# A change to a kernel

A Trainium2 kernel in raw Bass. Each change is traced through the code before it is run; then its result is given, and at the end why.

## The inputs

From the reference program:

~~~python
D_MODEL = 1024
BATCH = 1
SEQ = 512
DEPTH = 1
N_META = 16
SSM_WIDTH = D_MODEL // 2
SSM_GROUP = 16
SSM_GROUPS = SSM_WIDTH // SSM_GROUP
SSM_STATE = 64
MLSTM_WIDTH = D_MODEL // 2
MLSTM_HEADS = 4
MLSTM_HEAD_DIM = MLSTM_WIDTH // MLSTM_HEADS
MLSTM_CHUNK = 64
QK_CONV = 4
FFN_DIM = 2816
FFN_CONV = 3
NORM_EPS = 1e-6
PAD_LOG_INPUT_GATE = -1e4
IN_WIDTHS = (SSM_WIDTH, MLSTM_WIDTH, MLSTM_WIDTH, MLSTM_WIDTH, MLSTM_WIDTH, MLSTM_HEADS, MLSTM_HEADS, D_MODEL, D_MODEL)
IN_SPLITS = tuple(int(s) for s in np.cumsum(IN_WIDTHS)[:-1])
N_IN = int(sum(IN_WIDTHS))
HEAD_DIM = 64
N_HEADS = D_MODEL // HEAD_DIM
N_MOBA = N_HEADS // 4
N_FOX = (N_HEADS - N_MOBA) // 2
N_DIL = N_HEADS - N_MOBA - N_FOX
N_ALIBI = N_MOBA + N_DIL
MOBA_BLOCK = 256
MOBA_TOPK = 3
MOBA_QCHUNK = 32
FOX_QBLOCK = 128
DIL_PAIRS = ((128, 1), (512, 4), (2048, 16))
DIL_BLOCK = 128
D_FF = 4 * D_MODEL
QKV_COLS = 3 * D_MODEL
FOX_GATE_COLS = N_FOX * HEAD_DIM
W_MOBA = N_MOBA * HEAD_DIM
EPS = 1e-6
def setup_inputs(seed=0):
    out = dict(first_inputs(seed))
    for name, value in second_inputs(seed + 1).items():
        if name != "x":
            out[name + "_2"] = value
    return out
def setup_inputs(seed=0):
    import zlib
    import numpy as np
    out = dict(_drawn_inputs(seed))
    spreads = {}
    factors = {'g_mix_post': 3.292,
     'ssm_lambda_re': 8.0,
     'b_qk_conv': 4.444,
     'g_head_norm': 3.896,
     'g_ffn_pre': 3.214,
     'g_ffn_post': 4.757,
     'b_ffn_conv': 4.746,
     'attn_norm_2': 5.109,
     'b_forget_2': 3.489,
     'q_gain_2': 8.0,
     'k_gain_2': 8.0,
     'out_gain_2': 6.346,
     'mlp_norm_2': 4.356}
    for name, (base, spread) in spreads.items():
        noise = np.random.default_rng([zlib.crc32(name.encode()), seed]).standard_normal(out[name].shape)
        drawn = base * np.exp(spread * noise) if base else spread * noise
        out[name] = __import__('jax').numpy.asarray(drawn.astype(out[name].dtype))
    for name, factor in factors.items():
        out[name] = (out[name] * factor).astype(out[name].dtype)
    return out
~~~

## The kernel

This version passes the check below. Parts that the changes do not touch are left out, as marked.

~~~python
import math
from contextlib import contextmanager
import concourse.bass as bass
import numpy as np
from concourse import mybir
P = 128
D_MODEL = 1024
KT = D_MODEL // P
SEQ, META = 512, 16
T1 = SEQ + META
HALF = T1 // 2
SSM_W, SSM_GROUP, SSM_STATE = 512, 16, 64
PAIRS = SSM_W // SSM_GROUP // 2
CT = SSM_W // P
# ... lines 15 to 17 left out
HEADS1 = 4
FFN_TILES = 2816 // P
HEADS2, HD = 16, 64
N_MOBA, N_FOX = 4, 6
EPS = 1e-6
NEG = -1e30
LOOK = 2
RING = 4
PRE, POST = (0, 2, 4, 5), (1, 3)
GROUPS = ((0, 256), (256, 640), (640, 1024))
FOX_TILES = (2, 3, 4)
KA, KB = 5, 3
OB_BANK = (2, 6)
X_PARTS = (0, 1, 2, 4, 6, 8)
B_AFTER, GATE_AFTER, K_AFTER = (5, 6), 7, 10
C_AFTER = (8, 9)
# ... lines 34 to 40 stand in the diff
U_OUT = U_MERGE + KT
U_FFN = U_OUT + KT
FFN_CHUNKS = (8, 8, 6)
U_V2 = U_FFN + 2 * FFN_TILES + 3 * KT
U_F2 = U_V2 + KT
U_G0 = U_F2 + 1
U_QK2 = U_G0 + 1
U_OA = U_QK2 + 2 * KT + 2
U_OB = U_OA + KT
U_MLP = U_OB + KT // 2
MLP_CHUNKS = 4
UNITS = U_MLP + MLP_CHUNKS * 2 * KT
_COLS = [("g_mix_pre", 8), ("g_mix_post", 8), ("g_ffn_pre", 8), ("g_ffn_post", 8), ("b_qk", 8), ("w_qk", 32),
         ("g_head", 4), ("ssm_d", 4), ("attn_norm", 8), ("mlp_norm", 8), ("out_gain", 8), ("q_gain", 8),
         ("k_gain", 8), ("ffn_conv", 4 * FFN_TILES), ("lam_re", PAIRS), ("lam_im", PAIRS), ("log_dt", PAIRS),
         ("b_i", 1), ("b_f", 1), ("b_forget", 1)]
# ... lines 57 to 75 left out
    def do(self, ins, sem=None):
        sem = sem or self.steps
        ins.then_inc(sem, 1)
        self.n[sem.name] = self.n.get(sem.name, 0) + 1
        self.last = (sem, self.value(sem))
    def fence(self):
        if self.last is not None:
            self.eng.wait_ge(*self.last)
    @contextmanager
    def loop(self, trips, per_trip):
        before = dict(self.n)
# ... lines 87 to 91 left out
        for sem, k in per_trip.items():
# ... lines 93 to 100 left out
def build(nc, w_units, x_t, cols_in, consts_in, sel_in, ssm_b_in, ssm_c_in, alibi_in, dil_in, out):
# ... lines 102 to 109 left out
        at = place[0]
        place[0] += size
        return at
    def at(name, shape, where, dt=fp32):
        return nc.alloc_sbuf_tensor_at(name, [P] + shape, dt, offset=where)
# ... lines 115 to 119 left out
    hhi = fixed("h_hi", [KT, T1], f32r)
    hlo = fixed("h_lo", [KT, T1], f32r)
    Z2 = region(tile528)
    sq = [fixed(f"sq{j}", [T1]) for j in range(2)]
    acc = fixed("acc", [T1])
    rs = fixed("rs", [T1])
    consts = fixed("consts", [5, P])
    ident, ones, blk64, mask_st, mask_qk = (consts[:, j, :] for j in range(5))
    sel = fixed("sel", [4, P])
    cols = fixed("cols", [N_COLS])
    small = fixed("small", [500])
    rows = fixed("rows", [T1])
    Zu = region(4 * T1 * 4)
    Zv = region(5 * 512 * 4)
    R = region(16 * T1 * 4 + 3 * 4 * T1 * 4)
# ... lines 135 to 141 stand in the diff
    b_c = [at(f"b_step{j}", [2, PAIRS * 16], Z2 + 4096 + 2048 * j) for j in range(2)]
    kst = at("k_taps", [CT, P], Z2 + 6400)
    kblk = at("k_blk", [CT, 4, P], Z2 + 8512)
    ybhi = at("yb_hi", [HEADS1, T1], Z2, f32r)
    yblo = at("yb_lo", [HEADS1, T1], Z2 + 4 * T1 * 4, f32r)
    ysum = at("y_sum", [KT, T1], Z2)
    u = at("u", [CT, 4, CHUNKS], Zu)
    ya = at("y_a", [CT, T1], Zu)
    Wm = at("w_mlstm", [1360], Zu)
    num = at("num", [T1], Zu + 5440)
    b_pow = [at("b_pow0", [2, PAIRS * 32], Zv), at("b_pow1", [2, PAIRS * 32], Zv + 4096),
             at("b_pow2", [2, PAIRS * 32], Z2 + 12608), at("b_pow3", [2, PAIRS * 32], Z2 + 8512)]
    vs = at("v_tok", [5, 512], Zv)
    eye32 = at("eye32", [32], Zv + 8192)
    dmat = at("d_diag", [CT, 32], Zv + 8320)
    c_pow = at("c_pow", [2, PAIRS, STEP + 1, 32], R)
    bT = at("b_T", [2, CT, 4, P], R + 20480)
    ph = at("phase", [2, PAIRS, SEG], R + 36864)
# ... lines 160 to 168 stand in the diff
    fahi = at("ffn_hi", [KT, SEQ], R, f32r)
    falo = at("ffn_lo", [KT, SEQ], R + 16384, f32r)
    gp = [at(f"gate_pad{j}", [T1 + 2], R + 32768 + 2144 * j) for j in range(2)]
    cg = [at(f"gate_conv{j}", [SEQ], R + 37056 + 2048 * j) for j in range(2)]
    tup = [at(f"up{j}", [SEQ], R + 41152 + 2048 * j) for j in range(2)]
    ctmp = at("conv_tmp", [SEQ], R + 45312)
    V = at("v2_tok", [4, D_MODEL], R)
    sgf = at("fox_gate", [3, SEQ], R + 16384)
    qa = [at(f"q_aug{j}", [2, SEQ], R + 22528 + 8192 * j) for j in range(2)]
    ka = [at(f"k_aug{j}", [2, SEQ], R + 22528 + 4096 + 8192 * j) for j in range(2)]
    qr = [at(f"qk_raw{j}", [SEQ], R + 38912 + 2048 * j) for j in range(2)]
    Pb = [at(f"probs{j}", [3, SEQ], R + 43008 + 6144 * j) for j in range(2)]
    vT2 = [at(f"v2T{j}", [SEQ], R + 43008 + 2048 * j) for j in range(2)]
    qtmp = at("qk_tmp", [SEQ], R + 55296)
    yq = at("attn_out", [4, D_MODEL], Z2)
    dil = at("dil", [SEQ], Zu)
    ymoba = [at(f"y_moba{j}", [SEQ], Zv + 5120 + 2048 * j) for j in range(2)]
    ydhi = at("y_dil_hi", [KB, SEQ], R, f32r)
    ydlo = at("y_dil_lo", [KB, SEQ], R + 2048 * KB, f32r)
# ... lines 188 to 191 left out
    mahi = at("mlp_hi", [KT, SEQ], R, f32r)
    malo = at("mlp_lo", [KT, SEQ], R + 16384, f32r)
    sqm = [at(f"mlp_sq{j}", [SEQ], R + 16384 + 2048 * j) for j in range(KT)]
    rl = [at(f"relu{j}", [SEQ], R + 32768 + 2048 * j) for j in range(2)]
    r2 = [at(f"relu_sq{j}", [SEQ], R + 36864 + 2048 * j) for j in range(2)]
    ot = [at(f"out_tile{j}", [SEQ], R + 40960 + 2048 * j) for j in range(2)]
    PS = nc.alloc_psum_tensor("ps", [P, 8, 512], fp32)
    sems = {}
    def sem(name):
        if name not in sems:
            sems[name] = nc.alloc_semaphore(name)
        return sems[name]
# ... lines 204 to 209 left out
    def sm(name):
        j = PAIRS * SLOTS.index("ni" if name == "ai" else name)
        return small[:, j:j + PAIRS]
# ... lines 213 to 215 left out
    def col(name, j=0, n=1, p0=0, p1=P):
        return cols[p0:p1, COL[name] + j:COL[name] + j + n]
# ... lines 218 to 225 left out
    S_OFF = [0, 528, 928, 1200, 1344]
# ... lines 227 to 229 left out
    with block as block:
        @block.sync
        def _(sp):
            sp.dma_start(cols[:, :], cols_in).then_inc(sem("cols_in"), 16)
            for n in range(RING):
# ... lines 235 to 239 left out
                if n == 2:
                    sp.dma_start(c_c[0][:, :, :], ssm_c_in.rearrange("p (a b) -> p a b", a=2)).then_inc(sem("ssm_c_in"), 16)
# ... lines 242 to 258 left out
        def _(act):
# ... lines 260 to 269 left out
            def squares(norm, src, first_wait):
                for m in range(KT):
                    first_wait(m)
                    if m == 0:
                        act.wait_ge(sem("rs_ready"), norm)
                        A.do(dn.activation(acc[:, 0:src(0).shape[-1]], src(0), ACT.Square), sem("sq_ready"))
                    else:
                        if m >= 3:
                            act.wait_ge(sem("sq_added"), 6 * POST.index(norm) + m - 2)
                        A.do(dn.activation(sq[m % 2][:, 0:src(m).shape[-1]], src(m), ACT.Square), sem("sq_ready"))
            def tile_square(norm, m, src):
                if m == 0 and norm:
                    act.wait_ge(sem("rs_ready"), norm)
                if m >= 2:
                    act.wait_ge(sem("tile_summed"), (KT - 1) * PRE.index(norm) + m - 1)
                A.do(dn.activation(sq[m % 2][:, 0:src.shape[-1]], src, ACT.Square), sem("tile_sq"))
# ... lines 286 to 292 left out
            def step_sizes():
                A.do(dn.activation(sm("t"), col("log_dt", 0, PAIRS), ACT.Tanh, scale=1.0 / 16), sem("lam_act"))
            def phase_functions():
                act.wait_ge(sem("lam_dve"), 1)
                A.do(dn.activation(sm("s"), sm("f"), ACT.Sin, scale=0.5))
                A.do(dn.activation(sm("c"), sm("ca"), ACT.Sin))
                A.do(dn.activation(sm("th"), sm("rho"), ACT.Tanh, scale=0.5), sem("lam_act"))
# ... lines 300 to 302 left out
            for m in range(KT):
                if m in X_PARTS:
                    act.wait_ge(sem(f"x_in{X_PARTS.index(m)}"), 16)
                A.do(dn.activation(hhi[:, m, :], x[:, m, :], ACT.Identity, scale=col("g_mix_pre", m)), sem("h1_hi"))
# ... lines 307 to 311 left out
            def gate_rows():
                act.wait_ge(evacuated, U_GATES + 1)
                A.do(dn.activation(acc[0:4, :], acc[0:4, :], ACT.Identity, bias=col("b_f", 0, 1, 0, 4)), sem("gate_z"))
                act.wait_ge(sem("gate_abs"), 1)
                A.do(dn.activation(sq[1][0:4, :], sq[1][0:4, :], ACT.Exp))
                A.fence()
                A.do(dn.activation(sq[1][0:4, :], sq[1][0:4, :], ACT.Ln, bias=1.0), sem("gate_ln"))
            def chunk_tokens(t):
                act.wait_ge(sem("u_turned"), t + 1)
                A.do(dn.activation(u[:, t, :, :], PS[:, 4:8, 0:CHUNKS], ACT.Copy), sem("u_ready"))
            def b_expand(j):
                act.wait_ge(sem("b_step"), j + 1)
                if j == 0:
                    act.wait_ge(sem("zeros"), 5)
                for hf in range(2):
                    p, c = slice(64 * hf, 64 * hf + 64), slice(16 * hf, 16 * hf + 16)
                    A.do(dn.activation(b_pow[j][p, :, :].rearrange("p k (a b) -> p k a b", b=32)[:, :, :, c],
                                       b_c[j % 2][p, :, :].rearrange("p k (a b) -> p k a b", b=16), ACT.Copy),
                         sem("b_ready") if hf else None)
            def c_expand(j):
                act.wait_ge(sem("c_step"), j + 1)
                for hf in range(2):
# ... lines 334 to 353 stand in the diff
                    act.wait_ge(sem("ss_mm"), h)
                    act.wait_ge(sem("den_used"), h)
                A.do(dn.activation(two(sq[0][:, :]), PS[:, 4:6, 0:HALF], ACT.Copy))
                A.do(dn.activation(two(sq[1][:, :]), PS[:, 6:8, 0:HALF], ACT.Exp, scale=-2.0), sem("bc_done"))
                act.wait_ge(sem("r2c_ready"), 1)
                if h == 0:
                    act.wait_ge(sem("ya_lo"), CT)
                if h:
                    act.wait_ge(sem("nd_mm"), h)
                A.fence()
                for j in range(4):
                    A.do(dn.activation(Wm[:, S_OFF[j] + P:S_OFF[j] + S_LEN[j]], sq[0][:, P * (j + 1):T1], ACT.Exp,
                                       bias=r2c[:, 4 * j + h:4 * j + h + 1]))
                act.wait_ge(sem("diag_done"), 5 * (h + 1))
                for j in range(5):
                    k = min(P, S_LEN[j])
                    d = Wm[0:k, S_OFF[j]:S_OFF[j] + k]
                    A.do(dn.activation(d, d, ACT.Exp, bias=r2c[0:k, 4 * j + h:4 * j + h + 1]),
                         sem("w_ready") if j == 4 else None)
            def mlstm_num(h):
# ... lines 374 to 378 left out
                A.do(dn.activation(two(sq[0][:, :]), PS[:, 4:6, 0:HALF], ACT.Square), sem("numsq_ready"))
            def mlstm_out(h):
                act.wait_ge(sem("z_ready"), h + 1)
                A.do(dn.activation(sq[1][:, :], acc[:, :], ACT.Abs_reciprocal_sqrt), sem("sd_ready"))
                act.wait_ge(sem("yb_pre"), h + 1)
                A.do(dn.activation(ybhi[:, h, :], num[:, :], ACT.Copy), sem("yb_hi"))
            for n in range(U_GLU):
                split_hi(n + LOOK)
                if n == 0:
                    rsqrt(0, T1)
                    step_sizes()
                if n == 1:
                    phase_functions()
                if n == 2:
                    c_expand(0)
                    b_expand(0)
                if n == 3:
                    b_expand(1)
                if n == 4:
                    b_expand(2)
# ... lines 399 to 422 stand in the diff
                    A.do(dn.activation(r2c[0:16, 16:20], PS[0:16, 4, 16:20], ACT.Copy), sem("r2c_ready"))
                if n == K_AFTER:
                    act.wait_ge(sem("k_mm"), 1)
                    A.do(dn.activation(kst[:, :, :], PS[:, 4, :].rearrange("p (a b) -> p a b", a=CT), ACT.Copy), sem("k_out"))
                    act.wait_ge(sem("kz"), 1)
                    A.fence()
                    for s in range(STEP):
                        for g in range(4):
                            k = 32 * (STEP - s)
                            A.do(dn.activation(kblk[32 * s:32 * s + 32, :, g, 32 * s:P], kst[32 * g:32 * g + 32, :, 0:k],
                                               ACT.Copy), sem("k_ready") if g == 3 else None)
                if n in Y_AFTER:
                    t = Y_AFTER.index(n)
                    act.wait_ge(sem("y_mm"), t + 1)
                    A.do(dn.activation(ya[:, t, :].rearrange("p (c a b) -> p a b c", a=2, b=2),
                                       PS[:, 4:6, 0:2 * CHUNKS].rearrange("p a (b c) -> p a b c", b=2), ACT.Gelu_apprx_tanh),
                         sem("ya_ready"))
                if n in VT_AFTER:
                    j = VT_AFTER.index(n)
                    act.wait_ge(sem("vt_mm"), j + 1)
                    act.wait_ge(sem("vz"), 1)
                    A.do(dn.activation(vs[:, 0:4, P * j:P * j + P], PS[:, 6, :].rearrange("p (a b) -> p a b", a=4), ACT.Copy))
                    A.do(dn.activation(vs[0:16, 4, P * j:P * j + P], PS[0:16, 7, 0:P], ACT.Copy), sem("vs_ready"))
                if U_O <= n < U_GA:
                    j = n - U_O
                    act.wait_ge(evacuated, n + 1)
                    A.do(dn.activation(og[:, j, :], og[:, j, :], ACT.Sigmoid), sem("og_ready"))
# ... lines 450 to 453 left out
                if n >= U_GA - 1:
                    h, k = divmod(n - (U_GA - 1), 4)
                    if n >= U_GA:
                        act.wait_ge(evacuated, n + 1)
                        A.do(dn.activation(G[:, n - U_GA, :], G[:, n - U_GA, :], ACT.Sigmoid), sem("g_ready"))
                    if h < HEADS1:
                        (mlstm_weights, lambda h: None, mlstm_num, mlstm_out)[k](h)
            for n in range(U_GLU, U_MERGE):
                split_hi(n + LOOK)
            act.wait_ge(unit_done, U_MERGE)
            for m in range(CT):
                s = (U_GLU + m // 2) % 2
# ... lines 466 to 468 left out
                A.do(dn.activation(two(sq[m % 2][:, :]), view, ACT.Sigmoid), evacuated if m % 2 else sem("glu_sg"))
# ... lines 470 to 472 left out
            act.wait_ge(sem("s_mm"), HEADS1)
            act.dma_start(x[:, :, :], x_t.rearrange("p (a b) -> p a b", a=KT)).then_inc(sem("x_again"), 16)
            with A.loop(2, {hi_ready: 4, sem("mg_hi"): 4}) as i:
                for j in range(4):
                    split_hi(U_MERGE + j + LOOK, i * 4)
                    act.wait_ge(sem("mg_pre"), i * 4 + (j + 1))
                    A.do(dn.activation(hhi[:, bass.ds(i * 4 + j, 1), :].rearrange("p a b -> p (a b)"),
                                       sq[j % 2][:, :], ACT.Copy), sem("mg_hi"))
# ... lines 481 to 486 left out
            for m in range(KT):
                act.wait_ge(sem("x1_ready"), m + 1)
                A.do(dn.activation(hhi[:, m, :], x[:, m, :], ACT.Identity, scale=col("g_ffn_pre", m)), sem("h2_hi"))
# ... lines 490 to 523 left out
            for m in range(KT):
                act.wait_ge(sem("x2_ready"), m + 1)
                A.do(dn.activation(hhi[:, m, 0:SEQ], x[:, m, META:T1], ACT.Identity, scale=col("attn_norm", m)), sem("h3_hi"))
# ... lines 527 to 543 left out
            A.do(dn.activation(fox[0][0:N_FOX, :], fox[0][0:N_FOX, :], ACT.Identity,
                               bias=col("b_forget", 0, 1, 0, N_FOX)), sem("fox_z"))
# ... lines 546 to 548 left out
            A.do(dn.activation(fox[1][0:N_FOX, :], fox[1][0:N_FOX, :], ACT.Ln, bias=1.0), sem("fox_ln"))
            split_hi(U_G0 + LOOK)
            def qk_square(i, w):
# ... lines 552 to 554 left out
                A.do(dn.activation(sq[w][:, 0:SEQ], qr[w][:, :], ACT.Square), sem("qsq_ready"))
            def qk_rsqrt(i, w):
                act.wait_ge(sem("qms_ready"), 2 * i + w + 1)
                A.do(dn.activation((acc, rows)[w][:, 0:SEQ], sq[w][:, 0:SEQ], ACT.Abs_reciprocal_sqrt), sem("qrs_ready"))
            def exps(i, hh):
# ... lines 560 to 563 left out
                for t in range(4):
# ... lines 565 to 567 left out
                    A.do(dn.activation(Pb[hh][:, bank, c:c + w], PS[:, b + bank, c:c + w], ACT.Exp,
                                       bias=nm[:, 4 * hh + t:4 * hh + t + 1],
# ... lines 570 to 585 left out
            def moba_gain(m):
                act.wait_ge(sem("yt_mm"), m + 1)
                A.do(dn.activation(ymoba[m][:, :], PS[:, qk_unit(0, 1) % 2, :], ACT.Identity, scale=col("out_gain", m)),
                     sem("y_moba"))
            def y_hi(m):
# ... lines 591 to 594 left out
                src = sgf[:, m - FOX_TILES[0], :] if m in FOX_TILES else ymoba[m][:, :]
                A.do(dn.activation(hhi[:, m, 0:SEQ], src, ACT.Copy), sem("y2_hi"))
# ... lines 597 to 604 left out
            for j in range(3):
                act.wait_ge(evacuated, gate_unit(j) + 1)
                A.do(dn.activation(sgf[:, j, :], sgf[:, j, :], ACT.Sigmoid), sem("sgf_ready"))
# ... lines 608 to 655 left out
            for j in range(KB):
                act.wait_ge(sem("yt_mm"), KA + j + 1)
                A.do(dn.activation(ydhi[:, j, :], PS[:, 2 + j, :], ACT.Identity, scale=col("out_gain", KA + j)), sem("y2_hi"))
            for m in range(KT):
# ... lines 660 to 664 left out
                A.do(dn.activation(hhi[:, m, 0:SEQ], x[:, m, META:T1], ACT.Identity, scale=col("mlp_norm", m)), sem("h4_hi"))
# ... lines 666 to 693 left out
        def _(dve):
# ... lines 695 to 704 left out
            def tt(o, a, b, op, s=None):
                Dv.do(v.tensor_tensor(o, a, b, op), s)
# ... lines 707 to 713 left out
            def rstd(norm, n):
# ... lines 715 to 720 left out
                newton(rs[:, 0:n], acc[:, 0:n], sq[0][:, 0:n], rs[:, 0:n], sem("rs_ready"))
# ... lines 722 to 733 left out
            lr, li = col("lam_re", 0, PAIRS), col("lam_im", 0, PAIRS)
# ... lines 735 to 797 left out
            for m in range(KT):
                dve.wait_ge(sem("h1_hi"), m + 1)
                stt(hlo[:, m, :], x[:, m, :], col("g_mix_pre", m), f32(hhi[:, m, :]), M, S_, sem("h1_lo"))
# ... lines 801 to 807 left out
            for t in range(CT):
                ts(dmat[:, t, :], eye32[:, :], col("ssm_d", t), 0.0, M, A_, sem("d_ready"))
            def wide(name):
                return sm(name).unsqueeze(2).to_broadcast([P, PAIRS, 16])
            def b_step(j):
# ... lines 813 to 816 left out
                src, dst = b_c[(j + 1) % 2], b_c[j % 2]
                cr, ci = (wide("zr"), wide("zi")) if j == 0 else (wide("ar"), wide("ai"))
                sr, si = (src[:, k, :].rearrange("p (a b) -> p a b", b=16) for k in range(2))
# ... lines 820 to 828 left out
            def gate_rows():
                lf, ii = sq[1][0:4, :], sq[0][0:4, :]
                dve.wait_ge(sem("gate_z"), 1)
                stt(sq[1][0:4, :], acc[0:4, :], -1.0, acc[0:4, :], M, ALU.min, sem("gate_abs"))
                ts(ii, ii, col("b_i", 0, 1, 0, 4), None, A_)
                dve.wait_ge(sem("gate_ln"), 1)
                Dv.fence()
                stt(lf, acc[0:4, :], 0.0, lf, ALU.min, S_)
                Dv.fence()
                Dv.do(v.tensor_tensor_scan(acc[0:4, :], ones_row, lf, 0.0, M, A_))
                Dv.fence()
                tt(ii, ii, acc[0:4, :], S_)
                Dv.fence()
                Dv.do(v.tensor_tensor_scan(lf, zero_row, ii, NEG, A_, ALU.max))
                Dv.fence()
                tt(lf, lf, acc[0:4, :], A_)
                Dv.fence()
                ts(lf, lf, 0.0, None, ALU.max)
                Dv.fence()
                tt(rows[0:4, :], acc[0:4, :], lf, S_)
                Dv.do(v.tensor_copy(rows[32:36, :], lf), sem("rows_ready"))
            ones_row = ones[0:4, 0:1].to_broadcast([4, T1])
            zero_row = ident[0:4, 64:65].to_broadcast([4, T1])
            def rotate(t, sg, back):
                m0, m1, m2, m3 = (t_[:, :, :] for t_ in rot)
                pr, pi = (ph[:, k, 4 * t:4 * t + 4, :] for k in range(2))
                X = xst[t % 2]
                c0 = sg * SEG
                er, ei = (PS[:, 4:8, CHUNKS * k + c0:CHUNKS * k + c0 + SEG] for k in range(2))
                if back:
                    Dv.fence()
                    tt(m1, m0, pr, M)
                    tt(m3, m2, pi, M)
                    Dv.fence()
                    tt(X[:, 0, :, 1 + c0:1 + c0 + SEG], m1, m3, S_)
                    Dv.fence()
                    tt(m1, m0, pi, M)
                    tt(m3, m2, pr, M)
                    Dv.fence()
                    tt(X[:, 1, :, 1 + c0:1 + c0 + SEG], m1, m3, A_, sem("x_ready") if sg else None)
                    return
                if sg == 0:
# ... lines 871 to 880 stand in the diff
                tt(m0, er, pr, M)
                tt(m1, ei, pi, M)
                tt(m2, ei, pr, M)
                tt(m3, er, pi, M, sem("e_used") if sg else None)
                Dv.fence()
                tt(m0, m0, m1, A_)
                tt(m2, m2, m3, S_)
                Dv.fence()
                for g in range(4):
                    decay = sm("r4")[:, 4 * t + g:4 * t + g + 1].to_broadcast([P, SEG])
                    for k, w in ((0, rot[0]), (1, rot[2])):
                        start = X[:, k, g, SEG:SEG + 1] if sg else 0.0
                        Dv.do(v.tensor_tensor_scan(w[:, g, :], decay, w[:, g, :], start, M, A_))
            def mlstm_probs(h):
                dve.wait_ge(sem("w_ready"), h + 1)
                dve.wait_ge(sem("s_mm"), h + 1)
                sc = P ** -0.5
                stt(two(Wm[:, 0:T1]), PS[:, 6:8, 0:HALF], sc, two(Wm[:, 0:T1]), M, M)
                for j, (bank, c) in {1: (5, 0), 2: (4, 0), 3: (4, 272), 4: (4, 416)}.items():
                    k = min(P, S_LEN[j])
                    w = Wm[0:k, S_OFF[j]:S_OFF[j] + S_LEN[j]]
                    stt(w, PS[0:k, bank, c:c + S_LEN[j]], sc, w, M, M, sem("p_ready") if j == 4 else None)
            def mlstm_den(h):
                dve.wait_ge(sem("densq_ready"), h + 1)
                Dv.fence()
                tt(acc[:, :], acc[:, :], sq[1][:, :], ALU.max, sem("den_used"))
                Dv.fence()
                ts(acc[:, :], acc[:, :], EPS, 1e-36, M, A_)
            def mlstm_out(h):
# ... lines 910 to 913 left out
                newton(acc[:, :], sq[1][:, :], sq[0][:, :], acc[:, :])
# ... lines 915 to 919 left out
                stt(num[:, :], num[:, :], col("g_head", h), og[:, h, :], M, M, sem("yb_pre"))
                dve.wait_ge(sem("yb_hi"), h + 1)
                tt(yblo[:, h, :], num[:, :], f32(ybhi[:, h, :]), S_, sem("yb_lo"))
            for n in range(U_GLU):
# ... lines 924 to 926 left out
                if n - 1 in E_AFTER:
                    rotate(E_AFTER.index(n - 1), 0, True)
                if n - 2 in E_AFTER:
                    rotate(E_AFTER.index(n - 2), 1, True)
                if n == Y_AFTER[-1] + 1:
                    for j in range(CT):
                        dve.wait_ge(sem("ya_hi"), j + 1)
                        tt(yalo[:, j, :], ya[:, j, :], f32(yahi[:, j, :]), S_, sem("ya_lo"))
                dve.wait_ge(unit_done, n + 1)
                s = n % 2
                if n < U_GATES:
                    if n >= 2:
                        dve.wait_ge(sem("u_turned"), n - 1)
                    tt(sq[n % 2][:, :].rearrange("p (s b c) -> p b c s", s=STEP, b=2),
                       pair(s).rearrange("p b (c s) -> p b c s", s=STEP),
                       two(rs[:, :]).rearrange("p b (c s) -> p b c s", s=STEP), M, evacuated)
                elif n == U_GATES:
                    dve.wait_ge(sem("u_turned"), CT)
                    tt(two(sq[0][0:4, :]), PS[0:4, 2 * s:2 * s + 2, 0:HALF], two(rs[0:4, :]), M)
                    tt(two(acc[0:4, :]), PS[32:36, 2 * s:2 * s + 2, 0:HALF], two(rs[32:36, :]), M, evacuated)
                elif n < U_V:
                    if n == U_K:
                        dve.wait_ge(sem("c_ready"), STEP + 1)
                    tt(two(qk[:, n - U_Q, :]), pair(s), two(rs[:, :]), M, evacuated)
# ... lines 951 to 955 left out
                        dve.wait_ge(sem("vt_mm"), 1)
                    tt(two(vT[j][:, :]), pair(s), two(rs[:, :]), M, evacuated)
                elif n < U_GA:
                    tt(two(og[:, n - U_O, :]), pair(s), two(rs[:, :]), M, evacuated)
                else:
                    tt(two(G[:, n - U_GA, :]), pair(s), two(rs[:, :]), M, evacuated)
                if n == 0:
                    step_sizes()
                if n == 1:
                    discretise_1()
                    discretise_2()
                    discretise_3()
                    b_step(0)
                if n == 2:
                    b_step(1)
# ... lines 971 to 977 stand in the diff
                if n - 1 in E_AFTER:
                    rotate(E_AFTER.index(n - 1), 1, False)
                if n >= U_GA - 1:
                    h, k = divmod(n - (U_GA - 1), 4)
                    if h < HEADS1:
                        (lambda h: None, mlstm_probs, mlstm_den, mlstm_out)[k](h)
            for n in range(U_GLU, U_MERGE):
                split_lo(n + LOOK)
            for m in range(CT):
                tt(ya[:, m, :], f32(yahi[:, m, :]), f32(yalo[:, m, :]), A_)
                if m % 2:
                    dve.wait_ge(evacuated, U_GLU + m // 2 + 1)
                else:
                    dve.wait_ge(sem("glu_sg"), m // 2 + 1)
                Dv.fence()
                tt(ya[:, m, :], ya[:, m, :], sq[m % 2][:, :], M, sem("ya2_pre"))
# ... lines 994 to 996 left out
            Dv.n[evacuated.name] += U_MERGE - U_GLU
# ... lines 998 to 1000 left out
            with Dv.loop(2, {lo_ready: 4, evacuated: 4, sem("mg_pre"): 4, sem("mg_lo"): 4, dve_steps: 4}) as i:
                for j in range(4):
# ... lines 1003 to 1006 left out
                    tt(two(sq[j % 2][:, :]), pair(s), gslice(i * 4 + j), M)
                    tt(two(num[:, :]), PS[:, 4 + 2 * s:6 + 2 * s, 0:HALF], gslice(i * 4 + (KT + j)), M, evacuated)
                    Dv.fence()
                    tt(sq[j % 2][:, :], sq[j % 2][:, :], num[:, :], A_, sem("mg_pre"))
                    dve.wait_ge(sem("mg_hi"), i * 4 + (j + 1))
                    one = (slice(None), bass.ds(i * 4 + j, 1), slice(None))
                    tt(hlo[one].rearrange("p a b -> p (a b)"), sq[j % 2][:, :],
# ... lines 1014 to 1020 left out
            def residual(norm, gain, n, c0, ready, hi, lo, pre):
                rstd(norm, n)
                for m in range(KT + 1):
                    if m < KT:
                        tt(ysum[:, m, 0:n], ysum[:, m, 0:n], rs[:, 0:n], M)
                    if m:
                        dve.wait_ge(sem(hi), m)
                        stt(hlo[:, m - 1, 0:n], x[:, m - 1, c0:T1], col(pre, m - 1), f32(hhi[:, m - 1, 0:n]), M, S_, sem(lo))
                    if m < KT:
                        Dv.fence()
                        stt(x[:, m, c0:T1], ysum[:, m, 0:n], col(gain, m), x[:, m, c0:T1], M, A_, sem(ready))
# ... lines 1032 to 1119 left out
            def qk_ms(i, w):
                n = qk_unit(i, w)
                dve.wait_ge(sem("qstat_mm"), 2 * i + w + 1)
                ts(sq[w][:, 0:SEQ], PS[:, n % 2, :], (1.0, 1.0 / HD)[w], (HD * EPS, EPS)[w], M, A_, sem("qms_ready"))
            def qk_norm(i, w):
                dve.wait_ge(sem("qrs_ready"), 2 * i + w + 1)
                Dv.fence()
                newton(sq[w][:, 0:SEQ], (acc, rows)[w][:, 0:SEQ], qtmp[:, :], sq[w][:, 0:SEQ])
# ... lines 1128 to 1131 left out
                for hh in range(2):
                    a = slice(64 * hh, 64 * hh + 64)
                    g = cols[a, COL[("q_gain", "k_gain")[w]] + i:COL[("q_gain", "k_gain")[w]] + i + 1]
                    stt(dst[0:64, hh, :], qr[w][a, :], g, sq[w][a, 0:SEQ], M, M, sem("aug_ready"))
# ... lines 1136 to 1169 left out
            def fox_gate(m):
# ... lines 1171 to 1174 left out
                stt(sgf[:, j, :], PS[:, bank, :], col("out_gain", m), sgf[:, j, :], M, M, sem("yfox_pre"))
            def y_lo(m):
                dve.wait_ge(sem("y2_hi"), m + 1)
                src = sgf[:, m - FOX_TILES[0], :] if m in FOX_TILES else ymoba[m][:, :]
                tt(hlo[:, m, 0:SEQ], src, f32(hhi[:, m, 0:SEQ]), S_, sem("y2_lo"))
# ... lines 1180 to 1267 left out
            for j in range(KB):
                dve.wait_ge(sem("y2_hi"), KA + j + 1)
                stt(ydlo[:, j, :], PS[:, 2 + j, :], col("out_gain", KA + j), f32(ydhi[:, j, :]), M, S_, sem("y2_lo"))
            def h4_lo(m):
                dve.wait_ge(sem("h4_hi"), m + 1)
                stt(hlo[:, m, 0:SEQ], x[:, m, META:T1], col("mlp_norm", m), f32(hhi[:, m, 0:SEQ]), M, S_, sem("h4_lo"))
# ... lines 1274 to 1327 left out
        def _(pool):
            Po = Order(pool, pool_steps)
# ... lines 1330 to 1332 left out
            def tt(o, a, b, op, s=None):
                Po.do(g.tensor_tensor(o, a, b, op), s)
            def post_norm(norm, n):
                for m in range(1, KT - 1):
                    pool.wait_ge(sem("sq_ready"), KT * POST.index(norm) + m + 1)
                    Po.fence()
                    tt(acc[:, 0:n], acc[:, 0:n], sq[m % 2][:, 0:n], A_, sem("sq_added"))
            for j in (0, 2, 3, 1):
                Po.do(g.memset(b_pow[j][:, :, :], 0.0), sem("zeros"))
            Po.do(g.memset(c_pow[:, :, :, :, :], 0.0), sem("zeros"))
            pool.wait_ge(sem("ssm_c_in"), 16)
            Po.do(g.tensor_scalar(c_c[0][:, 1, :], c_c[0][:, 1, :], -1.0, None, M), sem("c_step"))
# ... lines 1345 to 1347 left out
            p_t = [at(f"phase_tmp{j}", [PAIRS * 32], R + (45312, 47360, 49536, 51584)[j]) for j in range(4)]
            Po.do(g.tensor_copy(pr[:, :, 0:1], sm("p4r").unsqueeze(2)))
            Po.do(g.tensor_copy(pi[:, :, 0:1], sm("p4i").unsqueeze(2)))
            m = 1
            while m < SEG:
                k = min(m, SEG - m)
                br, bi = (q[:, :, m - 1:m].to_broadcast([P, PAIRS, k]) for q in (pr, pi))
                t4 = [t[:, 0:PAIRS * k].rearrange("p (a b) -> p a b", a=PAIRS) for t in p_t]
                Po.fence()
# ... lines 1357 to 1360 left out
                Po.fence()
                tt(pr[:, :, m:m + k], t4[0], t4[1], S_)
                tt(pi[:, :, m:m + k], t4[2], t4[3], A_, sem("phases") if m + k == SEG else None)
                m += k
            wr, wi = (sm(k).unsqueeze(2).to_broadcast([P, PAIRS, 16]) for k in ("ar", "ai"))
            for j in range(STEP):
                cr, cn = (c_c[c_at(j)][:, k, :].rearrange("p (a b) -> p a b", b=16) for k in range(2))
                t3 = [t[:, :].rearrange("p (a b) -> p a b", b=16) for t in c_t]
                if j >= 2:
                    pool.wait_ge(sem("c_ready"), j)
                Po.fence()
                tt(t3[0], cr, wr, M)
                tt(t3[1], cn, wi, M)
                tt(t3[2], cn, wr, M)
                tt(t3[3], cr, wi, M)
                Po.fence()
                dr, dn_ = (c_c[c_at(j + 1)][:, k, :].rearrange("p (a b) -> p a b", b=16) for k in range(2))
                tt(dr, t3[0], t3[1], A_)
# ... lines 1379 to 1395 stand in the diff
                Po.fence()
# ... lines 1397 to 1402 stand in the diff
                for q in range(tiles):
                    src, dst = gp[f % 2], cg[f % 2]
                    w = [col("ffn_conv", 4 * f + k) for k in range(4)]
                    pool.wait_ge(evacuated, s0 + 2 * q + 1)
                    if f >= 2:
                        pool.wait_ge(sem("fa_pre"), f - 1)
                    Po.do(g.tensor_scalar(dst[:, :], src[:, META:META + SEQ], w[0], w[3], M, A_))
                    for k in (1, 2):
                        Po.fence()
                        Po.do(g.tensor_scalar(ctmp[:, :], src[:, META + k:META + k + SEQ], w[k], 0.0, M, A_))
                        Po.fence()
                        tt(dst[:, :], dst[:, :], ctmp[:, :], A_, sem("conv2_ready") if k == 2 else None)
                    f += 1
                s0 += 2 * tiles + KT
            post_norm(3, SEQ)
            pool.wait_ge(sem("yb_lo"), HEADS1)
            pool.dma_start(dil[:, :], dil_in).then_inc(sem("dil_in"), 16)
            pool.wait_ge(sem("fox_ready"), 1)
            for i in range(KT):
                if i >= 2:
                    pool.wait_ge(sem("qk_mm"), 2 * (i - 1))
                for hh in range(2):
                    h = 2 * i + hh
                    if N_MOBA <= h < N_MOBA + N_FOX:
                        src = fox[0][h - N_MOBA:h - N_MOBA + 1, :]
                    else:
                        src = alibi_in[h:h + 1, :]
                    pool.dma_start(ka[i % 2][64:65, hh, :], src).then_inc(sem(f"bias_in{i % 2}"), 16)
            pool.wait_ge(sem("group_ready"), 1)
            for g in range(2):
                a, b = GROUPS[g]
                for t in range(4):
                    Po.do(g_ts(yq[:, t, a:b], yq[:, t, a:b], gms[:, 4 * g + t:4 * g + t + 1], 0.0, M, A_), sem("yn_ready"))
        @block.tensor
        def _(pe):
# ... lines 1438 to 1459 left out
            def column_sums(n, src, start, stop):
                outs = [(4, 0, HALF), (5, HALF, HALF)] if n == T1 else [(4, 0, SEQ)]
                for b, c0, k in outs:
                    ins = mm(PS[:, b, 0:k], ones, src[:, c0:c0 + k], start=start, stop=stop)
                return ins
            def post_stat(norm, n):
                pe.wait_ge(sem("sq_added"), 6 * (POST.index(norm) + 1))
                column_sums(n, acc, True, False)
                pe.wait_ge(sem("sq_ready"), KT * (POST.index(norm) + 1))
                column_sums(n, sq[1], False, True).then_inc(sem("stat_mm"), 1)
            def tile_sum(norm, n, m):
                pe.wait_ge(sem("tile_sq"), KT * PRE.index(norm) + m + 1)
                column_sums(n, sqm[m] if norm == 5 else sq[m % 2], m == 0, m == KT - 1).then_inc(sem("tile_summed" if m < KT - 1 else "stat_mm"), 1)
            def turn_tokens(t):
# ... lines 1474 to 1478 left out
                for s in range(STEP):
                    for g in range(4):
                        q = slice(32 * g, 32 * g + 32)
                        ins = mm(PS[32 * s:32 * s + 32, 4 + g, 0:CHUNKS], ident[q, q], sq[t % 2][q, CHUNKS * s:CHUNKS * s + CHUNKS],
# ... lines 1483 to 1498 left out
            def gate_transposes():
                pe.wait_ge(sem("bt_copied"), 2 * CT)
                pe.wait_ge(sem("rows_ready"), 1)
                for j in range(5):
                    k = min(P, T1 - P * j)
                    ins = nc.tensor.transpose(PS[0:k, 4, 4 * j:4 * j + 4], sq[0][0:4, P * j:P * j + k], ident[0:4, 0:4])
                ins.then_inc(sem("r2_mm"), 1)
            def ssm_in(t):
# ... lines 1507 to 1520 left out
                ins.then_inc(sem("e_mm"), 1)
            def ssm_kernel():
# ... lines 1523 to 1535 left out
                ins.then_inc(sem("k_mm"), 1)
            def ssm_out(t):
# ... lines 1538 to 1543 left out
                X = xst[t % 2]
# ... lines 1545 to 1562 left out
                    pe.wait_ge(sem("densq_ready"), 1)
                for k in range(4):
                    nc.tensor.transpose(PS[:, 6, P * k:P * k + P], vT[j][:, P * k:P * k + P], ident)
                nc.tensor.transpose(PS[0:16, 7, 0:P], vT[j][:, 512:T1], ident).then_inc(sem("vt_mm"), 1)
            def mlstm_broadcast(h):
                pe.wait_ge(sem("sel_in"), 16)
                pe.wait_ge(sem("vs_ready"), CT if h else CT - 1)
                if h == 0:
                    pe.wait_ge(sem("ya_ready"), CT)
                if h:
                    pe.wait_ge(sem("z_ready"), h)
                    pe.wait_ge(sem("den_used"), h)
                for p0, b in ((0, 4), (32, 6)):
                    for k in range(2):
                        ins = mm(PS[:, b + k, 0:HALF], sel[p0:p0 + 4, h, :], rows[p0:p0 + 4, HALF * k:HALF * k + HALF],
                                 start=True, stop=True, tile_position=(p0, 0))
# ... lines 1579 to 1585 stand in the diff
                    k = min(P, S_LEN[j])
                    ins = mm(PS[0:k, bank, c:c + S_LEN[j]], qk[:, 4 + h, P * j:P * j + k], qk[:, h, P * j:T1],
                             start=True, stop=True)
                ins.then_inc(sem("s_mm"), 1)
            def mlstm_values(h):
                pe.wait_ge(sem("p_ready"), h + 1)
                for b, lhs in ((4, lambda j: vs[:, j, P * h:P * h + P]), (6, lambda j: ones)):
                    for k in range(2):
                        js = [j for j in range(5) if P * j < HALF * (k + 1)]
                        for j in js:
                            t0 = max(P * j, HALF * k)
                            n = HALF * (k + 1) - t0
                            o = S_OFF[j] + t0 - P * j
                            ins = mm(PS[:, b + k, t0 - HALF * k:HALF], lhs(j), Wm[:, o:o + n], start=(j == 0),
                                     stop=(j == js[-1]), skip_group_check=True)
                ins.then_inc(sem("nd_mm"), 1)
            def mlstm_norm(h):
                pe.wait_ge(sem("numsq_ready"), h + 1)
                for k in range(2):
                    ins = mm(PS[:, 4 + k, 0:HALF], ones, sq[0][:, HALF * k:HALF * k + HALF], start=True, stop=True)
                ins.then_inc(sem("ss_mm"), 1)
            pe.wait_ge(sem("consts_in"), 16)
            for n in range(U_GLU):
# ... lines 1609 to 1615 left out
                if n in B_AFTER:
                    b_transposes(B_AFTER.index(n))
# ... lines 1618 to 1621 left out
                if n in Y_AFTER:
                    ssm_out(Y_AFTER.index(n))
                if n in E_AFTER:
                    ssm_in(E_AFTER.index(n))
                if n in VT_AFTER:
                    v_transposes(VT_AFTER.index(n))
                if n >= U_GA - 1:
                    h, k = divmod(n - (U_GA - 1), 4)
                    if h < HEADS1:
                        (mlstm_broadcast, mlstm_scores, mlstm_values, mlstm_norm)[k](h)
            pe.wait_ge(sem("z_ready"), HEADS1)
            pe.wait_ge(sem("den_used"), HEADS1)
            pe.wait_ge(sem("ya_lo"), CT)
            for n in range(U_GLU, U_MERGE):
# ... lines 1636 to 1638 left out
            pe.wait_ge(sem("yb_lo"), HEADS1)
# ... lines 1640 to 1709 left out
            def qk_stat(i, w):
                pe.wait_ge(sem("qsq_ready"), 2 * i + w + 1)
                mm(PS[:, qk_unit(i, w) % 2, :], blk64, sq[w][:, 0:SEQ], start=True, stop=True).then_inc(sem("qstat_mm"), 1)
# ... lines 1713 to 1860 left out
def kernel(x, meta_tokens, g_mix_pre, g_mix_post, w_in, b_gates, ssm_lambda_re, ssm_lambda_im, ssm_b_re, ssm_b_im,
# ... lines 1862 to 1873 left out
    gates[:, 0:HEADS1] = w1[:, c0:c0 + HEADS1]
    gates[:, 32:32 + HEADS1] = w1[:, c0 + HEADS1:c0 + 2 * HEADS1]
    units = [unit(w1, m) for m in range(CT)] + [unit(gates, 0)]
    units += [unit(w1[:, SSM_W:], m) for m in range(16)]
    units += [unit(w1[:, c0 + 2 * HEADS1:], m) for m in range(2 * KT)]
# ... lines 1879 to 1914 left out
    def pairs(a):
        return np.asarray(a).reshape(PAIRS, P).T
    parts = {
        "g_mix_pre": feats(g_mix_pre[0]), "g_mix_post": feats(g_mix_post[0]), "g_ffn_pre": feats(g_ffn_pre[0]),
        "g_ffn_post": feats(g_ffn_post[0]), "b_qk": feats(b_qk_conv[0]),
        "w_qk": np.concatenate([feats(w_qk_conv[0][k]) for k in range(4)], 1),
# ... lines 1921 to 1926 left out
        "b_i": top(np.asarray(b_gates)[0][:HEADS1]), "b_f": top(np.asarray(b_gates)[0][HEADS1:]),
# ... lines 1928 to 1933 left out
    sel = np.zeros((36, HEADS1, P), np.float32)
    for h in range(HEADS1):
# ... lines 1936 to 1947 left out
    def diagonal(re, im):
        t = np.zeros((2, SSM_STATE, 2, PAIRS, SSM_GROUP), np.float32)
        for k, a in enumerate((re, im)):
            for g in range(2):
                t[g, :, k] = a.reshape(PAIRS, 2, SSM_STATE, SSM_GROUP)[:, g].transpose(1, 0, 2)
# ... lines 1953 to 1964 left out
~~~

## The check

Each version is built for the chip and then run in the instruction-level simulator with its race detector on. The run must end, and the outputs must be finite and agree with the reference within bounds. A version can fail by a data race, a semaphore race, a deadlock, NaN or inf, wrong values, a read of memory that it has not written, or a refusal by the build. The simulator fills memory that was never written with NaN and refuses most reads of bytes that still belong to an earlier tile. The race detector takes semaphore waits and drains, with what follows from them, as order. Queue order serves between TensorE's matmuls and transposes, except in the row-tile case below; on another engine it does not order a compute instruction's write after an earlier compute instruction's read, whatever the distance. It also counts as data races, when nothing orders them, two engines on one PSUM bank and 32-partition quadrant, reads included; two matmuls from different row tiles of one tiling mode into one bank and quadrant; and two Pool instructions in which different Q7 cores both read or both write the same 16 partitions, the cores being counted from each operand's start partition. A wait on an engine's compute instruction covers its earlier compute instructions. Most reads of SBUF or PSUM bytes last written under another tensor's name are refused, padding included.

## Change 1, to the kernel above

~~~diff
--- before.py
+++ after.py
@@ -34,7 +34,8 @@
 E_AFTER, Y_AFTER = (7, 10, 13, 16), (12, 15, 18, 19)
 BANK_DONE = (3, 2, 3, 4)
 VT_AFTER = (15, 18, 19, 23)
-CONV_LAG = 5
+CONV_AT = (17, 18, 20, 22, 24, 26, 28, 30)
+CONV_TILE = (0, 4, 1, 5, 2, 6, 3, 7)
 U_U, U_GATES, U_Q, U_K, U_V, U_O, U_GA = 0, 4, 5, 9, 13, 17, 21
 U_GLU = U_GA + 16
 U_MERGE = U_GLU + 2
@@ -135,7 +136,6 @@
     assert place[0] <= nc.sbuf_usable_end, (place[0], nc.sbuf_usable_end)
     x = at("x", [KT, T1], Zx)
     qk = at("qk", [2 * HEADS1, T1], Zx)
-    cv = [at(f"conv{j}", [T1], Z2 + 2112 * j) for j in range(2)]
     vT = [at(f"vT{j}", [T1], Z2 + 4288 + 2112 * j) for j in range(2)]
     vT += [acc, vT[0]]
     b_t = [at(f"b_tmp{j}", [PAIRS * 16], Z2 + 1024 * j) for j in range(4)]
@@ -160,9 +160,11 @@
     rot = [at(f"rot{j}", [4, SEG], R + 45312 + 1056 * j) for j in range(4)]
     xst = [at(f"x_state{j}", [2, 4, CHUNKS + 1], R + 49536 + 4256 * j) for j in range(2)]
     c_t = [at(f"c_tmp{j}", [PAIRS * 16], Zx + 8448 + 1024 * j) for j in range(4)]
-    c_c = [at("c_step0", [2, PAIRS * 16], R + 49536 + 4096)]
+    c_c = [at("c_step0", [2, PAIRS * 16], R + 49536 + 4288)]
     c_c += [at(f"c_step{j}", [2, PAIRS * 16], Zx + 8448 + 4096 + 2048 * (j - 1)) for j in (1, 2)]
     G = at("gates", [2 * KT, T1], R)
+    cv = [at(f"conv{j}", [T1], R + 2112 * (12 + j)) for j in range(2)]
+    tap = [at(f"conv_tap{j}", [T1], R + 2112 * (14 + j)) for j in range(2)]
     og = at("o_gate", [HEADS1, T1], R + 16 * T1 * 4)
     yahi = at("ya_hi", [CT, T1], R + 20 * T1 * 4, f32r)
     yalo = at("ya_lo", [CT, T1], R + 24 * T1 * 4, f32r)
@@ -334,20 +336,22 @@
                     p, c = slice(64 * hf, 64 * hf + 64), slice(16 * hf, 16 * hf + 16)
                     A.do(dn.activation(c_pow[p, :, :, j, c], c_c[c_at(j)][p, :, :].rearrange("p k (a b) -> p k a b", b=16),
                                        ACT.Copy), sem("c_ready") if hf else None)
-            def conv_taps(m):
-                if m == 0:
-                    act.wait_ge(sem("r2_mm"), 1)
+            def conv_taps(c):
+                m = CONV_TILE[c]
+                if c == 0:
+                    act.wait_ge(sem("e_mm"), CT)
                 else:
-                    act.wait_ge(sem("tap_added"), 3 * m)
-                if m >= 2:
-                    act.wait_ge(sem("qk_ready"), m - 1)
+                    act.wait_ge(sem("qk_ready"), c)
                 src = qk[:, m, :]
-                A.do(dn.activation(cv[m % 2][:, :], src, ACT.Identity, bias=col("b_qk", m), scale=col("w_qk", 24 + m)))
+                A.do(dn.activation(cv[c % 2][:, :], src, ACT.Identity, bias=col("b_qk", m), scale=col("w_qk", 24 + m)))
                 for k in range(1, 4):
                     if k == 3:
-                        act.wait_ge(sem("tap_added"), 3 * m + 1)
-                    A.do(dn.activation(sq[k % 2][:, 0:T1 - k], src[:, 0:T1 - k], ACT.Identity,
+                        act.wait_ge(sem("tap_added"), 3 * c + 1)
+                    A.do(dn.activation(tap[k % 2][:, 0:T1 - k], src[:, 0:T1 - k], ACT.Identity,
                                        scale=col("w_qk", 8 * (3 - k) + m)), sem("tap_ready"))
+            def conv_gate(c):
+                act.wait_ge(sem("tap_added"), 3 * c + 3)
+                A.do(dn.activation(tap[0][:, :], cv[c % 2][:, :], ACT.Sigmoid), sem("conv_sg"))
             def mlstm_weights(h):
                 act.wait_ge(sem("bc_mm"), h + 1)
                 if h:
@@ -399,24 +403,21 @@
                     b_expand(3)
                 if 1 <= n <= CT:
                     chunk_tokens(n - 1)
-                if n == U_GATES:
-                    gate_rows()
                 if n in B_AFTER:
                     ri = B_AFTER.index(n)
                     for t in range(CT):
                         act.wait_ge(sem("bt_mm"), ri * CT + t + 1)
                         A.do(dn.activation(bT[:, ri, t, :, :], PS[:, 4 + t, :].rearrange("p (a b) -> p a b", a=4), ACT.Copy),
                              sem("bt_copied"))
+                if n == U_GATES + 1:
+                    gate_rows()
                 if n in C_AFTER:
                     c_expand(1 + 2 * C_AFTER.index(n))
                     c_expand(2 + 2 * C_AFTER.index(n))
-                if 0 <= n - U_Q - CONV_LAG <= 2 * HEADS1:
-                    m = n - U_Q - CONV_LAG
-                    if m < 2 * HEADS1:
-                        conv_taps(m)
-                    if m:
-                        act.wait_ge(sem("tap_added"), 3 * m)
-                        A.do(dn.activation(qk[:, m - 1, :], cv[(m - 1) % 2][:, :], ACT.Silu), sem("qk_ready"))
+                if n - 1 in CONV_AT:
+                    conv_gate(CONV_AT.index(n - 1))
+                if n in CONV_AT:
+                    conv_taps(CONV_AT.index(n))
                 if n == GATE_AFTER:
                     act.wait_ge(sem("r2_mm"), 1)
                     A.do(dn.activation(r2c[:, 0:16], PS[:, 4, 0:16], ACT.Copy))
@@ -871,10 +872,11 @@
                     dve.wait_ge(sem("e_mm"), t + 1)
                     if t == 0:
                         dve.wait_ge(sem("phases"), 1)
+                    if t == 1:
                         dve.wait_ge(sem("c_ready"), 1)
                         dve.wait_ge(sem("c_step"), 2)
-                        for j in range(2):
-                            Dv.do(v.memset(xst[j][:, :, :, 0:1], 0.0))
+                    if t < 2:
+                        Dv.do(v.memset(xst[t][:, :, :, 0:1], 0.0))
                     if t >= 2:
                         dve.wait_ge(sem("y_mm"), t - 1)
                 Dv.fence()
@@ -971,7 +973,7 @@
                 if n == 3:
                     b_step(2)
                     b_step(3)
-                if n == U_GATES:
+                if n == U_GATES + 1:
                     gate_rows()
                 if n in E_AFTER:
                     rotate(E_AFTER.index(n), 0, False)
@@ -1379,17 +1381,20 @@
                 tt(dn_, t3[2], t3[3], S_, sem("c_step"))
             pool.wait_ge(sem("bt_mm"), 2 * CT)
             Po.do(g.memset(kblk[:, :, :, :], 0.0), sem("kz"))
-            for m in range(2 * HEADS1):
+            pool.wait_ge(sem("k_mm"), 1)
+            Po.do(g.memset(vs[:, 4, :], 0.0), sem("vz"))
+            def conv(c):
                 for k in range(1, 4):
-                    pool.wait_ge(sem("tap_ready"), 3 * m + k)
+                    pool.wait_ge(sem("tap_ready"), 3 * c + k)
                     Po.fence()
-                    tt(cv[m % 2][:, k:T1], cv[m % 2][:, k:T1], sq[k % 2][:, 0:T1 - k], A_, sem("tap_added"))
-                if m == 4:
-                    pool.wait_ge(sem("k_mm"), 1)
-                    Po.do(g.memset(vs[:, 4, :], 0.0), sem("vz"))
-            pool.wait_ge(sem("ya_lo"), CT)
-            Po.do(g.memset(Wm[:, S_OFF[4]:S_OFF[4] + 16], 0.0))
-            for h in range(HEADS1):
+                    tt(cv[c % 2][:, k:T1], cv[c % 2][:, k:T1], tap[k % 2][:, 0:T1 - k], A_, sem("tap_added"))
+                pool.wait_ge(sem("conv_sg"), c + 1)
+                Po.fence()
+                tt(qk[:, CONV_TILE[c], :], cv[c % 2][:, :], tap[0][:, :], M, sem("qk_ready"))
+            def diagonals(h):
+                if h == 0:
+                    pool.wait_ge(sem("ya_lo"), CT)
+                    Po.do(g.memset(Wm[:, S_OFF[4]:S_OFF[4] + 16], 0.0))
                 pool.wait_ge(sem("bc_done"), h + 1)
                 if h:
                     pool.wait_ge(sem("nd_mm"), h)
@@ -1397,6 +1402,11 @@
                 for j in range(5):
                     k = min(P, S_LEN[j])
                     tt(Wm[0:k, S_OFF[j]:S_OFF[j] + k], sq[0][0:k, P * j:P * j + k], mask_st[0:k, 0:k], A_, sem("diag_done"))
+            for n in range(CONV_AT[0], U_GLU):
+                if n >= U_GA - 1 and (n - (U_GA - 1)) % 4 == 0 and (n - (U_GA - 1)) // 4 < HEADS1:
+                    diagonals((n - (U_GA - 1)) // 4)
+                if n in CONV_AT:
+                    conv(CONV_AT.index(n))
             post_norm(1, T1)
             s0, f = U_FFN, 0
             for tiles in FFN_CHUNKS:
@@ -1579,7 +1589,7 @@
                 ins.then_inc(sem("bc_mm"), 1)
             def mlstm_scores(h):
                 pe.wait_ge(sem("bc_done"), h + 1)
-                pe.wait_ge(sem("qk_ready"), 2 * HEADS1)
+                pe.wait_ge(sem("qk_ready"), 2 * (h + 1))
                 for k in range(2):
                     mm(PS[:, 6 + k, 0:HALF], qk[:, 4 + h, 0:P], qk[:, h, HALF * k:HALF * k + HALF], start=True, stop=True)
                 for j, (bank, c) in {1: (5, 0), 2: (4, 0), 3: (4, 272), 4: (4, 416)}.items():
~~~

### Trace

1. The hunks in order.
 - Constants: CONV_LAG goes; CONV_AT = (17,18,20,22,24,26,28,30) and CONV_TILE arrive.
 - Buffers: `cv` moves from Z2 to R + 2112*12 and 13; new `tap` sits at R + 2112*14 and 15; `c_c[0]` moves from +4096 to +4288 above R + 49536.
 - ACT: `conv_taps` uses `tap`, waits e_mm/qk_ready/tap_added; new `conv_gate` increments conv_sg; `gate_rows` moves to n = 5, after the bT copies; the Silu goes.
 - DVE: the xst memsets and their waits are split by t; `gate_rows` moves to n = 5.
 - Pool: the vz memset moves ahead of the convolutions; `conv(c)` takes over qk_ready; `diagonals(h)` and `conv` are interleaved in one loop over n.
 - PE: `mlstm_scores` waits qk_ready 2*(h+1).

2. Space in R. `cv` takes R+25344 to 29568 and `tap` R+29568 to 33792, where `og` starts. The earlier tenant is bT, R+20480 to 36864. Its PE readers are `ssm_in`, the last after n = 16. `act.wait_ge(sem("e_mm"), CT)` precedes the first `cv` write at n = 17, which closes it for bT. The later tenants are G[12] to G[15], written by DVE at n = 33 to 36. For G[12] (`cv[0]`, last used by c = 6), ACT's `conv_taps(7)` at n = 30 waits qk_ready 7 and precedes `mlstm_num(2)`. DVE's `mlstm_den(2)` at n = 30 waits densq_ready 3. Its increment is in left-out lines, presumably in `mlstm_num`. For G[13] to G[15], `mlstm_probs(3)` on DVE at n = 33 waits s_mm 4, and `mlstm_scores(3)` waits qk_ready 8. Those are ordered.

3. `c_c[0]`. With PAIRS = 16 its size is 2048 bytes, R+53824 to 55872. xst[0] is 4256 bytes, R+49536 to 53792, so it no longer meets `c_c[0]`, and the t = 0 memset needs only the "phases" wait against phase_tmp2 and 3, which end at R+53632. xst[1] does overlap `c_c[0]`, and the t = 1 branch waits c_ready 1 and c_step 2 before its memset. This is sound.

4. Do the moved gate rows still have their inputs? DVE evacuates unit 4 into sq[0][0:4] and acc[0:4]. Its n = 5 evacuation goes to qk, so both survive. ACT at n = 5 first copies bT, which PE supplies after unit 5; it then waits evacuated 5 and produces gate_z. DVE answers with gate_abs, ACT with gate_ln. No wait points backward. PE's `gate_transposes` waits bt_copied 8 and rows_ready, both available after ACT's n = 6 and DVE's n = 5.

5. Does removing the r2_mm wait from `conv_taps` expose sq? ACT next writes sq[0] and sq[1] in `mlstm_weights(0)` at n = 20. It has waited r2_mm 1 at n = GATE_AFTER = 7, and PE had waited rows_ready before it, so the gate data's readers are finished.

6. The early vz memset overwrites eye32 and d_diag at Zv+8192 to 8832. `pool.wait_ge(sem("k_mm"), 1)` stands before it. ACT's vs copies wait vz at n = 15, well before Pool's first convolution wait can matter.

7. Convolution handshake, c = 0, ACT n = 17. `cv[0]`, tap[1], tap[0] are written with tap_ready 1 and 2. For k = 3 ACT waits tap_added 1, which Pool gives after its k = 1 add. Pool finishes at tap_added 3. ACT at n = 18 runs `conv_gate(0)`, waits 3, gives conv_sg 1; Pool multiplies into qk[0] and raises qk_ready to 1. ACT's `conv_taps(1)` waits qk_ready 1. tap[0] is rewritten by ACT only after its reader counted, and Pool's fences separate its own chain. Trip c = 1 ends with tap_added 6; at n = 19 `conv_gate(1)` gives conv_sg 2, and qk_ready reaches 2.

8. Next, n = 20, where both a convolution and `diagonals(0)` fall. U_GA - 1 = 20, so is the relative order on ACT and Pool compatible? On ACT the lines
 `if n in CONV_AT: conv_taps(CONV_AT.index(n))`
 stand earlier in the body than
 `(mlstm_weights, lambda h: None, mlstm_num, mlstm_out)[k](h)`.
 ACT's stream is therefore taps(2), then weights(0). On Pool the loop has `diagonals((n - (U_GA - 1)) // 4)` first and `conv(CONV_AT.index(n))` after it, so its stream is diagonals(0), then conv(2).

9. Values for that meeting. ACT taps(2) waits qk_ready 2, met. It issues `cv[0]`, then tap_ready 7 and 8. At k = 3 it meets `act.wait_ge(sem("tap_added"), 3 * c + 1)`, that is tap_added >= 7. tap_added stands at 6, and the seventh increment is the k = 1 add inside Pool's conv(2). Pool is in diagonals(0): ya_lo reaches 4 from DVE at n = 20 (if not held earlier), the Wm memset runs, then `pool.wait_ge(sem("bc_done"), h + 1)` needs bc_done 1. That increment is the Exp activation in `mlstm_weights(0)`, behind ACT's blocked wait. ACT waits for Pool and Pool waits for ACT.

10. Could another increment release either side? tap_added appears only in `conv`, and bc_done only in `mlstm_weights`, in the printed lines. Both engines take their waits in queue order, so neither can pass its blocked wait. The old Pool code finished all eight convolutions before its first bc_done wait, so this cycle is new. PE's `mlstm_broadcast(0)` supplies bc_mm but cannot move ACT past tap_added 7. The cycle does not depend on timing.

11. The rest, briefly. The same order would recur at n = 24 and 28. The score waits of 2, 4, 6, 8 match CONV_TILE's pairs (0,4), (1,5), (2,6), (3,7), so q and k of head h are ready by count. The new Pool multiply takes only SBUF fp32 operands, so GPSIMD's lack of PSUM access is not in play. `conv_gate` writes the whole of tap[0], so the full-width product reads no unwritten column.

12. Weighing. Aliasing, gate timing and the xst split show no unordered access. The cycle at n = 20, between ACT's tap_added >= 7 and Pool's bc_done >= 1, is met on every schedule. The forecast is a run that stops with ACT, Pool and then the other engines waiting for ever.

Verdict before the run: it deadlocks (chance of passing: 3 in 100).

### Result

The version deadlocked.

~~~text
DeadlockException: Deadlock detected!
simulate(): machine quiescent with 12 timeline(s) still parked — deadlock:
  Core 0: ACT waits for PL, PL waits for ACT.
  The program has branches, so an instruction said to be still to come may never run.
  Core 0: ACT is stuck at I-487 (Activation, kernel.py:350): tap_added (Sem157) is 6 and must be >= 7. PL I-4889 (TensorTensor, kernel.py:1336) would add 1, but comes 7 instructions after I-4881, where PL is stuck; 17 more instructions would add to it.
  Core 0: PL is stuck at I-4881 (EventSemaphore, just before kernel.py:1336): bc_done (Sem163) is 0 and must be >= 1. ACT I-492 (Activation, kernel.py:361) would add 1, but comes 4 instructions after I-487, where ACT is stuck; 3 more instructions would add to it.
  Core 0: DVE is stuck at I-2625 (TensorTensor, kernel.py:704): hi_ready (Sem104) is 23 and mus
~~~

## Trying a fix

Steps 8 to 10 found this. ACT's I-487 is the k = 3 tap, tap_added 6 against 7; PL's I-4881 is `diagonals(0)`, bc_done 0 against 1. Swapping Pool instead fails: `conv(2)` needs conv_sg 3, given after `mlstm_weights(0)`, which needs diag_done. So ACT's taps move behind the weights.

~~~diff
--- before.py
+++ after.py
@@ -417,6 +417,4 @@
                 if n - 1 in CONV_AT:
                     conv_gate(CONV_AT.index(n - 1))
-                if n in CONV_AT:
-                    conv_taps(CONV_AT.index(n))
                 if n == GATE_AFTER:
                     act.wait_ge(sem("r2_mm"), 1)
@@ -460,4 +458,6 @@
                     if h < HEADS1:
                         (mlstm_weights, lambda h: None, mlstm_num, mlstm_out)[k](h)
+                if n in CONV_AT:
+                    conv_taps(CONV_AT.index(n))
             for n in range(U_GLU, U_MERGE):
                 split_hi(n + LOOK)
~~~

At n = 20, 24 and 28 both engines now take the head's weights and diagonals before the convolution, whose gate follows one trip later. Score waits 2, 4, 6, 8 are still met. `conv_taps(7)` now follows `mlstm_num(2)`, so reuse of `cv[0]` by G[12] rests on `mlstm_out(2)` at n = 31, likely through DVE's sd_ready wait, before n = 33. The main risk is a hidden race in left-out lines. Chance of passing: 86 in 100.

The patched version passed the check.

The run confirms that issuing ACT's taps after the weights ends the deadlock; the patched version was not run on a chip. This cures the fault. The hunk also moves the taps at n = 17, 18, 22, 26 and 30 to the end of their trips, though no `diagonals` call falls there. The claim that swapping Pool's calls fails was not run. The `sd_ready` wait of DVE's `mlstm_out(2)` is a guess at left-out lines, but the reuse of `cv[0]` by G[12] does not need it. The printed `dve.wait_ge(sem("yb_hi"), h + 1)` of `mlstm_out(2)` waits at n = 31 for an increment that ACT gives after `conv_taps(7)`, which has waited `qk_ready` 7.

## Why change 1 failed

The rule, from the code and the message: two in-order queues that wait on each other must take their shared steps in compatible order. Before the change, both queues had the convolutions ahead of the heads: Pool's whole convolution loop stood before its head loop, and ACT's taps and Silus ended at n = 18, before `mlstm_weights(0)` at n = 20. No head's wait could stand before an add.

A chip would hang too: the debugging page of the Trainium skill gives unsatisfiable semaphore waits as a cause of hangs, and neither engine can pass its wait.

The trace in hindsight. The forecast was right, and steps 8 and 9 decided it by the true cause. The message's counts agree with the code: 1 + 17 increments of `tap_added` remain of 24, and 1 + 3 of 4 for `bc_done`. Step 2 rested partly on left-out lines for `densq_ready` ("presumably in `mlstm_num`"). The patched version keeps the layout of steps 2 and 3 and passed, so the simulator accepts it. Step 11 foresaw the recurrence at n = 24 and 28, which the failing run did not reach. The trace did not mention the second cycle through `conv_sg` and `diag_done`, which a swap on Pool alone would meet; the try counted it, and no run showed it.

To carry over. When a change interleaves two handshakes between the same two engines in one loop, write out both engines' order over all the trips in which both are open, since a handshake may end in a later trip, and check each wait against what stands ahead of its increment on the other queue. Check the last wait of each helper as well as its first.
